# A change to a kernel

A Trainium2 kernel in Tile. Each change is traced through the code before it is run; then its result is given, and at the end why.

## The inputs

From the reference program:

~~~python
D_MODEL = 1024
BATCH = 1
SEQ = 1024
DEPTH = 2
N_A = DEPTH // 2
N_B = DEPTH - N_A
HEAD_DIM = 64
N_HEADS = D_MODEL // HEAD_DIM
N_META = 16
BLOCK = 128
PAD = BLOCK - N_META
D_DECAY_LORA = max(32, int(round(1.8 * D_MODEL ** 0.5 / 32)) * 32)
D_AAA_LORA = max(32, int(round(1.8 * D_MODEL ** 0.5 / 32)) * 32)
D_MV_LORA = max(32, int(round(1.3 * D_MODEL ** 0.5 / 32)) * 32)
D_GATE_LORA = max(32, int(round(0.6 * D_MODEL ** 0.8 / 32)) * 32)
D_FF = int(math.ceil(8 * D_MODEL / 3 / 256)) * 256
CONV_WIDTH = 3
GN_EPS = 64e-5
RMS_EPS = 1e-6
kernel_name = "yoco_rwkv7_stickbreaking_hybrid"
_drawn_inputs = setup_inputs
def setup_inputs(seed: int = 0) -> dict:
    key = jax.random.key(seed)
    ks = jax.random.split(key, 40)
    counter = iter(range(40))
    def nk():
        return ks[next(counter)]
    def nrm(shape, s):
        return jax.random.normal(nk(), shape, jnp.float32) * s
    def uni(shape, lo, hi):
        return jax.random.uniform(nk(), shape, jnp.float32, lo, hi)
    D, F2 = D_MODEL, 2 * D_FF
    nv = max(N_A - 1, 0)
    return {
        "x": nrm((BATCH, SEQ, D), 1.0),
        "meta_tokens": nrm((N_META, D), 1.0),
        "norm_mix_g": 1.0 + nrm((DEPTH, D), 0.02),
        "norm_ffn_g": 1.0 + nrm((DEPTH, D), 0.02),
        "ffn_up": nrm((DEPTH, D, F2), D ** -0.5),
        "ffn_conv_w": nrm((DEPTH, CONV_WIDTH, F2), CONV_WIDTH ** -0.5),
        "ffn_conv_b": nrm((DEPTH, F2), 0.01),
        "ffn_down": nrm((DEPTH, D_FF, D), D_FF ** -0.5),
        "rw_mix": uni((N_A, 6, D), 0.0, 1.0),
        "rw_wr": nrm((N_A, D, D), D ** -0.5),
        "rw_wk": nrm((N_A, D, D), D ** -0.5),
        "rw_wv": nrm((N_A, D, D), D ** -0.5),
        "rw_wo": nrm((N_A, D, D), D ** -0.5),
        "rw_w0": uni((N_A, D), -6.5, -1.0),
        "rw_w1": nrm((N_A, D, D_DECAY_LORA), D ** -0.5),
        "rw_w2": nrm((N_A, D_DECAY_LORA, D), 0.1 * D_DECAY_LORA ** -0.5),
        "rw_a0": nrm((N_A, D), 0.1),
        "rw_a1": nrm((N_A, D, D_AAA_LORA), D ** -0.5),
        "rw_a2": nrm((N_A, D_AAA_LORA, D), 0.1 * D_AAA_LORA ** -0.5),
        "rw_g1": nrm((N_A, D, D_GATE_LORA), D ** -0.5),
        "rw_g2": nrm((N_A, D_GATE_LORA, D), D_GATE_LORA ** -0.5),
        "rw_kk": 0.85 + nrm((N_A, D), 0.05),
        "rw_ka": 1.0 + nrm((N_A, D), 0.05),
        "rw_rk": nrm((N_A, N_HEADS, HEAD_DIM), 0.1),
        "rw_lnx_g": 1.0 + nrm((N_A, D), 0.02),
        "rw_lnx_b": nrm((N_A, D), 0.01),
        "rw_v0": 1.0 + nrm((nv, D), 0.1),
        "rw_v1": nrm((nv, D, D_MV_LORA), D ** -0.5),
        "rw_v2": nrm((nv, D_MV_LORA, D), 0.1 * D_MV_LORA ** -0.5),
        "kv_norm_g": 1.0 + nrm((D,), 0.02),
        "sb_wk": nrm((D, D), D ** -0.5),
        "sb_wv": nrm((D, D), D ** -0.5),
        "sb_wq": nrm((N_B, D, D), D ** -0.5),
        "sb_wo": nrm((N_B, D, D), D ** -0.5),
        "final_norm_g": 1.0 + nrm((D,), 0.02),
    }
def setup_inputs(seed=0):
    import zlib
    import numpy as np
    out = dict(_drawn_inputs(seed))
    spreads = {}
    factors = {'norm_ffn_g': 3.132,
     'ffn_conv_b': 6.061,
     'rw_w1': 8.0,
     'rw_w2': 8.0,
     'rw_lnx_g': 4.947,
     'rw_lnx_b': 8.0,
     'kv_norm_g': 16.108,
     'final_norm_g': 8.111}
    for name, (base, spread) in spreads.items():
        noise = np.random.default_rng([zlib.crc32(name.encode()), seed]).standard_normal(out[name].shape)
        drawn = base * np.exp(spread * noise) if base else spread * noise
        out[name] = __import__('jax').numpy.asarray(drawn.astype(out[name].dtype))
    for name, factor in factors.items():
        out[name] = (out[name] * factor).astype(out[name].dtype)
    return out
~~~

## The kernel

This version passes the check below. Parts that the changes do not touch are left out, as marked.

~~~python
import math
from contextlib import ExitStack
import concourse.bass as bass
import concourse.tile as tile
from concourse import mybir
from concourse.masks import make_identity
from concourse._compat import with_exitstack
F32 = mybir.dt.float32
F32R = mybir.dt.float32r
AF = mybir.ActivationFunctionType
ALU = mybir.AluOpType
AX = mybir.AxisListType
PSUM = bass.MemoryType.PSUM
DRAM = bass.MemoryType.DRAM
P = 128
D = 1024
KT = 8
NMETA = 16
SEQ = 1024
L = NMETA + SEQ
NP = 8
FF = 2816
NF = FF // P
KAPPA = math.exp(-0.5)
GN_EPS = 64e-5
RMS_EPS = 1e-6
TT = 104
NT = L // TT
SEGS = [(0, 528), (528, 512)]
CHUNKS3 = [(0, 348), (348, 346), (694, 346)]
SEG_OFF = {0: 16, 1: 0}
def halves(n):
    return [(0, n // 2), (n // 2, n // 2)]
@with_exitstack
def kernel_body(ctx: ExitStack, tc: tile.TileContext, a: dict, out: bass.AP, dbg=None, upto=99):
    nc = tc.nc
    mm = nc.tensor.matmul
    V = nc.vector
    S = nc.scalar
    G = nc.gpsimd
    cp = ctx.enter_context(tc.tile_pool(name="cp", bufs=1))
    wp = ctx.enter_context(tc.tile_pool(name="wp", bufs=2))
    mp = ctx.enter_context(tc.tile_pool(name="mp", bufs=1))
    dr = ctx.enter_context(tc.tile_pool(name="dr", bufs=1, space=DRAM))
    pp = ctx.enter_context(tc.tile_pool(name="pp", bufs=1, space=PSUM))
    def ps_d(name):
        return pp.tile([P, 512], F32, tag="d", bufs=3, name=name)
    def ps_a(name):
        return pp.tile([P, 512], F32, tag="a", bufs=2, name=name)
    def ps_c(name):
        return pp.tile([P, 512], F32, tag="c", bufs=2, name=name)
    def ps_y(name):
        return pp.tile([P, 512], F32, tag="y", bufs=1, name=name)
    def mtile(shape, name, dt=F32R):
        return mp.tile(shape, dt, tag="M", bufs=16, name=name)
    def f(ap):
        return ap.bitcast(F32)
    def copy_act(o, i, scale=1.0):
        S.activation(o, i, AF.Copy, scale=scale)
    ident = cp.tile([P, P], F32, name="ident")
    make_identity(nc, ident)
    ones = cp.tile([P, P], F32, name="ones")
    V.memset(ones, 1.0)
    blk = cp.tile([P, P], F32, name="blk")
# ... lines 65 to 67 left out
    sel2 = cp.tile([P, 2], F32, name="sel2")
# ... lines 69 to 71 left out
    blkm = cp.tile([P, P], F32, name="blkm")
# ... lines 73 to 77 left out
    def addp(name, ap2d, n):
        base[name] = sum(r[1] for r in rows)
        rows.append((ap2d, n))
# ... lines 81 to 99 left out
    pcol = cp.tile([P, nrows], F32, name="pcol")
    der = cp.tile([P, 56], F32, name="der")
    def pc(name, i):
        j = base[name] + i
        return pcol[:, j : j + 1]
    def load_params(pool):
        pos = 0
        ntile = (nrows + P - 1) // P
        tiles = []
        for i in range(ntile):
            t = pool.tile([P, P], F32, tag="prow", bufs=2, name=f"prow{i}")
# ... lines 111 to 125 left out
    def wprep(src, kt, m, name, gname=None, gi=0):
        wf = wp.tile([P, kt, m], F32, tag="wf", name=f"wf_{name}")
        nc.sync.dma_start(wf, src)
        if gname is not None:
            b0 = base[gname] + gi
            gb = pcol[:, b0 : b0 + kt].unsqueeze(2).broadcast_to([P, kt, m])
            G.tensor_tensor(wf, wf, gb, op=ALU.mult)
        wh = wp.tile([P, kt, m], F32R, tag="wh", name=f"wh_{name}")
        wl = wp.tile([P, kt, m], F32R, tag="wl", name=f"wl_{name}")
        copy_act(wh, wf)
        G.tensor_tensor(wl, wf, f(wh), op=ALU.subtract)
        return wh, wl
    def wview(w2d, m0, m):
        return w2d.rearrange("(t p) m -> p t m", p=P)[:, :, m0 : m0 + m]
    def dense(ps, W, X, n, c0, kts=None, m0=0, m=P, start=True, stop=True):
        wh, wl = W
        nk = len(X)
        for k in range(nk):
            xh, xl = X[k]
            mm(ps[0:m, 0:n], wh[:, k, m0 : m0 + m], xh[:, c0 : c0 + n], start=start and k == 0, stop=False)
            mm(ps[0:m, 0:n], wh[:, k, m0 : m0 + m], xl[:, c0 : c0 + n], start=False, stop=False)
            mm(ps[0:m, 0:n], wl[:, k, m0 : m0 + m], xh[:, c0 : c0 + n], start=False, stop=stop and k == nk - 1)
    small = ctx.enter_context(tc.tile_pool(name="small", bufs=2))
    def rsqrt_small(x, p, n, scale, eps, mx, name):
        xs = small.tile([P, 16], F32, tag="rx", name=f"rx_{name}")[0:p, 0:n]
# ... lines 151 to 154 left out
        r = small.tile([P, 16], F32, tag="rr", name=f"rr_{name}")[0:p, 0:n]
        t = small.tile([P, 16], F32, tag="rt", name=f"rt_{name}")[0:p, 0:n]
        S.activation(t, xs, AF.Sqrt)
        V.reciprocal(r, t)
        V.tensor_tensor(t, r, r, op=ALU.mult)
        V.tensor_tensor(t, t, xs, op=ALU.mult)
        V.tensor_scalar(t, t, -0.5, 1.5, op0=ALU.mult, op1=ALU.add)
        V.tensor_tensor(r, r, t, op=ALU.mult)
        return r
    def token_rep(rs, dst, name):
        for g0 in range(0, NT, 4):
            gn = min(4, NT - g0)
            ps = ps_a(f"rep_{name}{g0}")
            for i in range(gn):
                dg = small.tile([P, P], F32, tag="dg", name=f"dg_{name}{g0}{i}")
                V.tensor_scalar(dg[0:TT, 0:TT], ident[0:TT, 0:TT], rs[:, g0 + i : g0 + i + 1], None, op0=ALU.mult)
                mm(ps[:, i * TT : (i + 1) * TT], ones[0:TT, :], dg[0:TT, 0:TT], start=True, stop=True)
            copy_act(dst[:, g0 * TT : (g0 + gn) * TT], ps[:, 0 : gn * TT])
    rsrep = None
    xT_s = [dr.tile([P, L], F32, name=f"xT_s{i}") for i in range(KT)]
    hn_s = [dr.tile([P, L], F32, name=f"hn_s{i}") for i in range(KT)]
    r_s = [[dr.tile([P, n], F32, name=f"r_s{i}_{s}") for s, (o, n) in enumerate(SEGS)] for i in range(KT)]
    k_s = [[dr.tile([P, n], F32, name=f"k_s{i}_{s}") for s, (o, n) in enumerate(SEGS)] for i in range(KT)]
    y_s = [dr.tile([P, L], F32, name=f"y_s{i}") for i in range(KT)]
    o_s = [dr.tile([P, L], F32, name=f"o_s{i}") for i in range(KT)]
    with tc.tile_pool(name="p0", bufs=1) as p0:
        load_params(p0)
        x = a["x"][0]
        ss = p0.tile([P, 16], F32, name="ss0")
        xtok = []
        for i in range(NT):
            t = p0.tile([P, D], F32, tag="xtok", bufs=NT, name=f"xtok{i}")
# ... lines 187 to 191 left out
            sq = p0.tile([P, D], F32, tag="sq0", bufs=2, name=f"sq0{i}")
# ... lines 193 to 195 left out
        rep0 = p0.tile([P, L], F32, name="rep0")
        token_rep(rs0, rep0, "n0")
        for kt in range(KT):
            xT = p0.tile([P, L], F32, tag="xT", bufs=3, name=f"xT{kt}")
# ... lines 200 to 208 left out
            hn = p0.tile([P, L], F32, tag="hn", bufs=3, name=f"hn{kt}")
            V.scalar_tensor_tensor(hn, xT, pc("norm_mix_g", kt), rep0, op0=ALU.mult, op1=ALU.mult)
            nc.scalar.dma_start(hn_s[kt], hn)
    def rwkv(rp):
        NS = 528
        scanm = rp.tile([P, NS], F32, name="scanm")
# ... lines 215 to 217 left out
        maskA = rp.tile([P, 2, 64], F32, name="maskA")
        V.memset(maskA, 1.0)
        mask0 = rp.tile([64, 2, 32], F32, name="mask0")
# ... lines 221 to 229 left out
        xinit = rp.tile([P, 8, 32], F32, name="xinit")
# ... lines 231 to 236 left out
        st = [rp.tile([P, 64], F32, tag=f"S{p}", bufs=2, name=f"S0_{p}") for p in range(NP)]
        state = {p: None for p in range(NP)}
        def H(name, dt=F32):
            return rp.tile([P, NS], dt, tag="H", bufs=NH_BUFS, name=name)
        NH_BUFS = 13
        SUB = G
        def mixes(i, s):
            o, n = SEGS[s]
            X = []
            for kt in range(KT):
                hs = rp.tile([P, NS + 1], F32, tag="hs", bufs=2, name=f"hs{s}{i}{kt}")
                if o == 0:
                    V.memset(hs[:, 0:1], 0.0)
                    nc.sync.dma_start(hs[:, 1 : n + 1], hn_s[kt][:, 0:n])
                else:
                    nc.sync.dma_start(hs[:, 0 : n + 1], hn_s[kt][:, o - 1 : o + n])
                t = rp.tile([P, NS], F32, tag="mt", bufs=2, name=f"mt{s}{i}{kt}")[:, 0:n]
                S.activation(t, hs[:, 1 : n + 1], AF.Copy, scale=der[:, i * 8 + kt : i * 8 + kt + 1])
                V.scalar_tensor_tensor(t, hs[:, 0:n], pc("mix", i * 8 + kt), t, op0=ALU.mult, op1=ALU.add)
                xm = mtile([P, 2, NS], f"xm{s}{i}{kt}")
                copy_act(xm[:, 0, 0:n], t)
                G.tensor_tensor(xm[:, 1, 0:n], t, f(xm[:, 0, 0:n]), op=ALU.subtract)
                X.append((xm[:, 0, :], xm[:, 1, :]))
            return X
        def lora_in(s):
            o, n = SEGS[s]
            LW = rp.tile([P, 2, NS], F32R, tag="LW", name=f"LW{s}")
            GH = rp.tile([P, 2, NS], F32R, tag="GH", name=f"GH{s}")
            G3 = rp.tile([96, NS], F32R, tag="G3", name=f"G3{s}")
            for j, (mi, wn, fn) in enumerate(((1, "rw_w1", AF.Tanh), (4, "rw_a1", AF.Copy))):
                X = mixes(mi, s)
                W = wprep(wview(a[wn][0], 0, 64), KT, 64, f"l1{j}{s}")
                t = rp.tile([P, NS], F32, tag="mt", bufs=2, name=f"l1t{j}{s}")
                for c0, cn in halves(n):
                    ps = ps_d(f"l1p{j}{s}{c0}")
                    dense(ps, W, X, cn, c0, m=64)
                    S.activation(t[0:64, c0 : c0 + cn], ps[0:64, 0:cn], fn)
                copy_act(LW[0:64, j, 0:n], t[0:64, 0:n])
                V.tensor_tensor(LW[64:128, j, 0:n], t[0:64, 0:n], f(LW[0:64, j, 0:n]), op=ALU.subtract)
            X = mixes(5, s)
            W = wprep(wview(a["rw_g1"][0], 0, 128), KT, 128, f"g1{s}")
            t = rp.tile([P, NS], F32, tag="mt", bufs=2, name=f"g1t{s}")
            for c0, cn in halves(n):
                ps = ps_d(f"g1p{s}{c0}")
                dense(ps, W, X, cn, c0)
                S.activation(t[:, c0 : c0 + cn], ps[:, 0:cn], AF.Sigmoid)
            copy_act(GH[:, 0, 0:n], t[:, 0:n])
            V.tensor_tensor(GH[:, 1, 0:n], t[:, 0:n], f(GH[:, 0, 0:n]), op=ALU.subtract)
            W = wprep(wview(a["rw_g1"][0], 128, 32), KT, 32, f"g1b{s}")
            t = rp.tile([P, NS], F32, tag="mt", bufs=2, name=f"g1u{s}")
            for c0, cn in halves(n):
                ps = ps_d(f"g1q{s}{c0}")
                dense(ps, W, X, cn, c0, m=32)
                S.activation(t[0:32, c0 : c0 + cn], ps[0:32, 0:cn], AF.Sigmoid)
            copy_act(G3[0:32, 0:n], t[0:32, 0:n])
            copy_act(G3[64:96, 0:n], t[0:32, 0:n])
            V.tensor_tensor(G3[32:64, 0:n], t[0:32, 0:n], f(G3[0:32, 0:n]), op=ALU.subtract)
            return LW, GH, G3
        def proj_spill(mi, wn, dst, s):
            o, n = SEGS[s]
            X = mixes(mi, s)
            for p in range(NP):
                W = wprep(wview(a[wn][0], p * P, P), KT, P, f"{wn}{p}{s}")
                t = rp.tile([P, NS], F32, tag="mt", bufs=2, name=f"{wn}t{p}{s}")
                for c0, cn in halves(n):
                    ps = ps_d(f"{wn}p{p}{s}{c0}")
                    dense(ps, W, X, cn, c0)
                    V.tensor_copy(t[:, c0 : c0 + cn], ps[:, 0:cn])
                nc.sync.dma_start(dst[p][s], t[:, 0:n])
        def head_rs(sq, n, scale, eps, mx, name):
# ... lines 307 to 314 left out
            for h in range(2):
                bc = rp.tile([P, 3, 2, 64], F32, tag="bc", bufs=2, name=f"bc_{name}{h}")
# ... lines 317 to 328 left out
            return res
        def chunks(s):
            if s == 0:
                return [(8, 0, 16, 32)] + [(i, 16 + 64 * i, 64, 64) for i in range(8)]
            return [(i, 64 * i, 64, 64) for i in range(8)]
        def stage_d(p, s, X, lora, ctxd):
            o, n = SEGS[s]
            LW, GH, G3 = lora
            units = []
            def load():
                l2 = wp.tile([P, 4, P], F32, tag="wf", name=f"l2_{p}{s}")
                cs = slice(p * P, (p + 1) * P)
                for h in range(2):
                    nc.sync.dma_start(l2[64 * h : 64 * h + 64, 0, :], a["rw_w2"][0][:, cs])
                    nc.sync.dma_start(l2[64 * h : 64 * h + 64, 1, :], a["rw_a2"][0][:, cs])
                nc.sync.dma_start(l2[:, 2, :], a["rw_g2"][0][0:128, cs])
                for h in range(3):
                    nc.sync.dma_start(l2[32 * h : 32 * h + 32, 3, :], a["rw_g2"][0][128:160, cs])
                l2h = rp.tile([P, 4, P], F32R, tag="l2h", bufs=1, name=f"l2h_{p}{s}")
                l2l = rp.tile([P, 4, P], F32R, tag="l2l", bufs=1, name=f"l2l_{p}{s}")
                copy_act(l2h[:, 0:3, :], l2[:, 0:3, :])
                copy_act(l2h[0:96, 3, :], l2[0:96, 3, :])
                V.tensor_tensor(l2l[:, 0:3, :], l2[:, 0:3, :], f(l2h[:, 0:3, :]), op=ALU.subtract)
                V.tensor_tensor(l2h[64:96, 3, :], l2[64:96, 3, :], f(l2h[64:96, 3, :]), op=ALU.subtract)
                ctxd["l2"] = (l2h, l2l)
                ctxd["s"] = H(f"s{p}{s}")
                ctxd["a"] = H(f"a{p}{s}")
            def lora_wa(j, c0, cn):
                def go():
                    l2h, l2l = ctxd["l2"]
                    ps = ps_d(f"l2p{p}{s}{j}{c0}")
                    mm(ps[:, 0:cn], l2h[:, j, :], LW[:, j, c0 : c0 + cn], start=True, stop=False)
                    mm(ps[:, 0:cn], l2l[0:64, j, :], LW[0:64, j, c0 : c0 + cn], start=False, stop=True)
                    S.activation(
                        ctxd["s" if j == 0 else "a"][:, c0 : c0 + cn], ps[:, 0:cn], AF.Sigmoid,
                        bias=pc("w0" if j == 0 else "a0", p),
                    )
                return go
            def lora_g(c0, cn):
                def go():
                    l2h, l2l = ctxd["l2"]
                    if c0 == 0:
                        ctxd["g"] = H(f"g{p}{s}")
                    ps = ps_d(f"l2g{p}{s}{c0}")
                    mm(ps[:, 0:cn], l2h[:, 2, :], GH[:, 0, c0 : c0 + cn], start=True, stop=False)
                    mm(ps[:, 0:cn], l2h[:, 2, :], GH[:, 1, c0 : c0 + cn], start=False, stop=False)
                    mm(ps[:, 0:cn], l2l[:, 2, :], GH[:, 0, c0 : c0 + cn], start=False, stop=False)
                    mm(ps[:, 0:cn], l2h[0:96, 3, :], G3[:, c0 : c0 + cn], start=False, stop=True)
                    copy_act(ctxd["g"][:, c0 : c0 + cn], ps[:, 0:cn])
                return go
            def vproj(c0, cn):
                def go():
                    if c0 == 0:
                        ctxd["W"] = wprep(wview(a["rw_wv"][0], p * P, P), KT, P, f"wv{p}{s}")
                        ctxd["v"] = H(f"v{p}{s}")
                    ps = ps_d(f"vp{p}{s}{c0}")
                    dense(ps, ctxd["W"], X, cn, c0)
                    copy_act(ctxd["v"][:, c0 : c0 + cn], ps[:, 0:cn])
                return go
            hv = halves(n)
            units.append(load)
            for j in range(2):
                for c0, cn in hv:
                    units.append(lora_wa(j, c0, cn))
            for c0, cn in hv:
                units.append(vproj(c0, cn))
            for c0, cn in hv:
                units.append(lora_g(c0, cn))
            return units
        def stage_e(p, s, cd):
            o, n = SEGS[s]
            chs = chunks(s)
            nm = f"{p}{s}"
            k = H(f"k{nm}")
# ... lines 403 to 414 left out
            sq = H(f"sq{nm}")
# ... lines 416 to 421 left out
            V.tensor_scalar(sq[:, 0:n], av[:, 0:n], pc("ka", p), der[:, 48 + p : 49 + p], op0=ALU.mult, op1=ALU.add)
            G.tensor_tensor(k[:, 0:n], k[:, 0:n], sq[:, 0:n], op=ALU.mult)
            G.tensor_tensor(av[:, 0:n], kk[:, 0:n], av[:, 0:n], op=ALU.mult)
            BK = rp.tile([P, 1024], F32, tag="BK", bufs=1, name=f"BK{nm}")
            AR = mtile([P, 1024], f"AR{nm}", F32)
            sets = [(8, 64, off, BK, AR)]
            if s == 0:
                BK0 = rp.tile([P, 64], F32, tag="BK0", bufs=1, name=f"BK0{nm}")
                AR0 = rp.tile([P, 64], F32, tag="AR0", bufs=2, name=f"AR0{nm}")
# ... lines 431 to 433 left out
            pcs = rp.tile([P, 9], F32, tag="pcs", bufs=2, name=f"pcs{nm}")
            for nch, cl, o0, tb, tr in sets:
                def dv(t, h, nch=nch, cl=cl):
                    return t.rearrange("p (c h t) -> p c h t", c=nch, h=2)[:, :, h, 0:cl]
                def sv3(t, nch=nch, cl=cl, o0=o0):
                    return t[:, o0 : o0 + nch * cl].rearrange("p (c t) -> p c t", t=cl)
# ... lines 440 to 447 left out
                V.tensor_scalar(dv(tr, 0)[:, :, 0:1], sv3(kk)[:, :, 0:1], -1.0, None, op0=ALU.mult)
                ps0 = 0 if cl == 64 else 8
                V.tensor_copy(pcs[:, ps0 : ps0 + nch].unsqueeze(2), sv3(Pd)[:, :, cl - 1 : cl])
            V.scalar_tensor_tensor(r[:, 0:n], r[:, 0:n], pc("rk", p), k[:, 0:n], op0=ALU.mult, op1=ALU.mult)
            bv = H(f"bv{nm}")
            vc = sq
            for c0, cn in halves(n):
# ... lines 455 to 457 left out
                pm = ps_a(f"vm{nm}{c0}")
                mm(pm[:, 0:cn], blkm, v[:, c0 : c0 + cn], start=True, stop=True)
                V.tensor_tensor(vc[:, c0 : c0 + cn], v[:, c0 : c0 + cn], pm[:, 0:cn], op=ALU.subtract)
            Aa = rp.tile([P, 8, 2, 64], F32, tag="Aa", bufs=1, name=f"Aa{nm}")
            Ar = mtile([P, 8, 2, 64], f"Ar{nm}", F32)
            for c4 in range(0, 8, 4):
                for e in range(2):
# ... lines 465 to 475 left out
            if s == 0:
                Aa0 = rp.tile([64, 2, 32], F32, tag="Aa0", bufs=1, name=f"Aa0{nm}")
                Ar0 = rp.tile([64, 2, 32], F32, tag="Ar0", bufs=2, name=f"Ar0{nm}")
                for e in range(2):
                    rsl = slice(64 * e, 64 * e + 64)
                    ps = ps_a(f"A{nm}8{e}")
                    mm(ps[0:64, 0:64], BK0[rsl], AR0[rsl], start=True, stop=True)
                    for h, dst in ((0, Aa0), (1, Ar0)):
                        V.tensor_tensor(dst[:, e, :], ps[0:64, h * 32 : h * 32 + 32], mask0[:, h, :], op=ALU.mult)
            BKt = mtile([P, 8, 2, 64], f"BKt{nm}", F32)
            UV = mtile([P, 8, 2, 64], f"UV{nm}", F32)
            for e in range(2):
                rsl = slice(64 * e, 64 * e + 64)
                ps = ps_a(f"bt{nm}{e}")
                for c in range(8):
# ... lines 491 to 500 left out
            if s == 0:
                BKt0 = rp.tile([64, 2, 64], F32, tag="BKt0", bufs=2, name=f"BKt0{nm}")
                UV0 = rp.tile([64, 2, 64], F32, tag="UV0", bufs=2, name=f"UV0{nm}")
# ... lines 504 to 513 left out
            XT = rp.tile([P, 8, 64], F32, tag="XT", bufs=2, name=f"XT{nm}")
            KV = rp.tile([P, 8, 64], F32, tag="KV", bufs=2, name=f"KV{nm}")
            AD = dr.tile([4, 8, 32, 32], F32, tag="AD", bufs=2, name=f"AD{nm}")
            for q in range(4):
                e, b = q // 2, q % 2
                nc.sync.dma_start(
                    AD[q].rearrange("c j t -> j c t"), Aa[32 * q : 32 * q + 32, 0:8, e, 32 * b : 32 * b + 32]
                )
            AT = rp.tile([P, 32, 32], F32, tag="AT", bufs=1, name=f"AT{nm}")
            for g in range(4):
                nc.sync.dma_start(AT[32 * g : 32 * g + 32], AD.rearrange("q c j t -> (q c) j t"))
            XL = rp.tile([P, 8, 32], F32, tag="XL", bufs=1, name=f"XL{nm}")
            V.tensor_copy(XL, xinit)
            pr = rp.tile([P, 8, 32], F32, tag="prd", bufs=1, name=f"prd{nm}")
            def substitute(eng, X, A, tmp, nl, size):
                for j in range(size - 1):
                    ni = j // 4 + 1
                    w = size - 1 - j
                    shp = [nl, ni, w]
                    eng.tensor_tensor(
                        tmp[0:nl, 0:ni, 0:w], A[0:nl, j : j + 1, j + 1 : size].broadcast_to(shp),
                        X[0:nl, 0:ni, j : j + 1].broadcast_to(shp), op=ALU.mult,
                    )
                    eng.tensor_tensor(
                        X[0:nl, 0:ni, j + 1 : size], X[0:nl, 0:ni, j + 1 : size], tmp[0:nl, 0:ni, 0:w], op=ALU.add
                    )
            substitute(SUB, XL, AT, pr, P, 32)
            XD = dr.tile([4, 8, 32, 32], F32, tag="XD", bufs=2, name=f"XD{nm}")
# ... lines 542 to 544 left out
            X11 = rp.tile([P, 8, 32], F32, tag="x32", bufs=2, name=f"X11{nm}")
            X11t = rp.tile([P, 8, 32], F32, tag="x32", bufs=2, name=f"X11t{nm}")
            for q in range(4):
# ... lines 548 to 550 left out
                if b == 0:
                    nc.sync.dma_start(X11t[sl], XD[q].rearrange("c j t -> j c t"))
                    V.transpose(X11[sl].rearrange("p m t -> p (m t)"), X11t[sl].rearrange("p m t -> p (m t)"))
                else:
                    V.memset(XT[sl, :, 0:32], 0.0)
            ps = ps_a(f"G{nm}")
            for c in range(8):
# ... lines 558 to 563 left out
            GT = rp.tile([P, 8, 32], F32, tag="x32", bufs=2, name=f"GT{nm}")
# ... lines 565 to 575 left out
            for e in range(2):
                sl = slice(64 * e, 64 * e + 32)
                copy_act(XT[sl, :, 32:64], ps[sl, 0:256].rearrange("p (m t) -> p m t", t=32))
            if s == 0:
                XT0 = rp.tile([64, 32], F32, tag="XT0", bufs=2, name=f"XT0{nm}")
                KV0 = rp.tile([64, 64], F32, tag="KV0", bufs=2, name=f"KV0{nm}")
                AD0 = dr.tile([2, 32, 32], F32, tag="AD0", bufs=2, name=f"AD0{nm}")
                for e in range(2):
                    nc.sync.dma_start(AD0[e], Aa0[32 * e : 32 * e + 32, e, :])
                AT0 = rp.tile([8, 32, 32], F32, tag="AT", bufs=1, name=f"AT0{nm}")
                XL0 = rp.tile([8, 8, 32], F32, tag="XL", bufs=1, name=f"XL0{nm}")
                for g in range(4):
                    nc.sync.dma_start(AT0[2 * g : 2 * g + 2], AD0)
                    nc.sync.dma_start(XL0[2 * g : 2 * g + 2], xinit[32 * g : 32 * g + 2])
                pr0 = rp.tile([8, 8, 32], F32, tag="prd", bufs=1, name=f"prd0{nm}")
                substitute(G, XL0, AT0, pr0, 8, 16)
                XD0 = dr.tile([2, 32, 32], F32, tag="XD0", bufs=2, name=f"XD0{nm}")
                xdv = XD0.rearrange("e (i g) t -> g e i t", g=4)
                for g in range(4):
                    nc.sync.dma_start(xdv[g], XL0[2 * g : 2 * g + 2])
                nc.sync.dma_start(XT0, XD0.rearrange("e j t -> (e j) t"))
# ... lines 597 to 605 left out
            if s == 0:
# ... lines 607 to 610 left out
                copy_act(KV0, ps[0:64, 0:64])
            def get(slot):
                if slot == 8:
                    return AR0.rearrange("p (h t) -> p h t", h=2), Ar0, BKt0, UV0, XT0, KV0
                return (
                    AR[:, slot * 128 : slot * 128 + 128].rearrange("p (h t) -> p h t", h=2),
                    Ar[:, slot], BKt[:, slot], UV[:, slot], XT[:, slot], KV[:, slot],
                )
            return dict(get=get, pcs=pcs, bv=bv, g=cd["g"])
        def stage_c(p, s, ed, units):
            o, n = SEGS[s]
            nm = f"{p}{s}"
            y = H(f"y{nm}")
            chs = chunks(s)
            pcs = ed["pcs"]
            for ci, (slot, col, cr, C) in enumerate(chs):
                S0 = state[p]
                arv, Ar, BKt, UV, XT, KV = ed["get"](slot)
                if S0 is not None:
                    R = rp.tile([P, 64], F32, tag="R", bufs=2, name=f"R{nm}{slot}")
                    c1 = ps_c(f"c1{nm}{slot}")
                    for e in range(2):
                        es = slice(64 * e, 64 * e + 64)
                        mm(c1[es, 0:64], arv[es, 0, :], S0[es, :], start=True, stop=True)
                    V.tensor_tensor(R, c1[:, 0:64], KV, op=ALU.add)
                else:
                    R = KV
                c2 = ps_c(f"c2{nm}{slot}")
                for e in range(2):
                    us = slice(C * e, C * e + C)
                    mm(c2[us, 0:64], XT[us, 0:C], R[us, :], start=True, stop=True)
                V.tensor_copy(UV[0:C, 0, :], c2[0:C, 0:64])
                copy_act(UV[C : 2 * C, 1, :], c2[C : 2 * C, 0:64])
                c3 = ps_c(f"c3{nm}{slot}")
                for e in range(2):
                    es = slice(64 * e, 64 * e + 64)
                    mm(c3[es, 0:64], BKt[0 : 2 * C, e, :], UV[0 : 2 * C, e, :], start=True, stop=True)
                S1 = rp.tile([P, 64], F32, tag=f"S{p}", bufs=2, name=f"S{nm}{slot}")
                pcol_ = pcs[:, slot : slot + 1]
                if S0 is not None:
                    Sp = rp.tile([P, 64], F32, tag="Sp", bufs=2, name=f"Sp{nm}{slot}")
                    G.tensor_scalar(Sp, S0, pcol_, None, op0=ALU.mult)
                    V.scalar_tensor_tensor(S1, c3[:, 0:64], pcol_, Sp, op0=ALU.mult, op1=ALU.add)
                else:
                    V.tensor_scalar(S1, c3[:, 0:64], pcol_, None, op0=ALU.mult)
                yp = ps_y(f"yp{nm}{slot}")
                for e in range(2):
                    es = slice(64 * e, 64 * e + 64)
                    mm(
                        yp[es, 0:C], UV[0 : 2 * C, e, :], Ar[0 : 2 * C, e, 0:C], start=True, stop=S0 is None,
                    )
                    if S0 is not None:
                        mm(yp[es, 0:C], S0[es, :], arv[es, 1, :], start=False, stop=True)
                copy_act(y[:, col : col + cr], yp[:, 0:cr])
                state[p] = S1
                nu = (len(units) + len(chs) - 1 - ci) // (len(chs) - ci) if units else 0
                for _ in range(nu):
                    if units:
                        units.pop(0)()
            while units:
                units.pop(0)()
            return y
        def stage_f(p, s, ed, y):
            o, n = SEGS[s]
            nm = f"{p}{s}"
            sq = rp.tile([P, NS], F32, tag="mt", bufs=2, name=f"ysq{nm}")
            S.activation(sq[:, 0:n], y[:, 0:n], AF.Square)
            for pr, c0, cn in head_rs(sq, n, 1.0 / 64, GN_EPS, None, f"gn{nm}"):
                V.scalar_tensor_tensor(
                    y[:, c0 : c0 + cn], y[:, c0 : c0 + cn], pc("lnx_g", p), pr[:, 0:cn], op0=ALU.mult, op1=ALU.mult
                )
            V.scalar_tensor_tensor(
                y[:, 0:n], ed["bv"][:, 0:n], pc("lnx_b", p), y[:, 0:n], op0=ALU.add, op1=ALU.add
            )
            G.tensor_tensor(y[:, 0:n], y[:, 0:n], ed["g"][:, 0:n], op=ALU.mult)
            nc.sync.dma_start(y_s[p][:, o : o + n], y[:, 0:n])
        for s in range(2):
# ... lines 688 to 692 left out
            X = mixes(3, s)
            cds = [dict() for _ in range(NP)]
            eds = [None] * NP
            for p in range(2):
                for u in stage_d(p, s, X, lora, cds[p]):
                    u()
                eds[p] = stage_e(p, s, cds[p])
            for p in range(NP):
                units = stage_d(p + 2, s, X, lora, cds[p + 2]) if p + 2 < NP else []
                y = stage_c(p, s, eds[p], units)
                stage_f(p, s, eds[p], y)
                if p + 2 < NP:
                    eds[p + 2] = stage_e(p + 2, s, cds[p + 2])
    if upto >= 1:
        with tc.tile_pool(name="rp", bufs=1) as rp:
            rwkv(rp)
    def rest(tp):
        def T(name, dt=F32, shape=(P, L)):
            return tp.tile(list(shape), dt, tag="T", bufs=24, name=name)
        def split_load(src, name):
            X = []
            for kt in range(KT):
                t = mtile([P, L], f"{name}f{kt}", F32)
                nc.sync.dma_start(t, src[kt])
                hi = T(f"{name}h{kt}", F32R)
                lo = T(f"{name}l{kt}", F32R)
                copy_act(hi, t)
                V.tensor_tensor(lo, t, f(hi), op=ALU.subtract)
                X.append((hi, lo))
            return X
        def token_stats(h, name):
# ... lines 724 to 735 left out
            rep = cp.tile([P, L], F32, tag="rsrep", bufs=1, name=f"rsrep{name}")
            token_rep(r, rep, name)
            return rep
        def ffn(h, l, up):
            X = []
# ... lines 741 to 751 left out
            def col(j):
                return pcol[:, j : j + 1]
            for f0, fn in groups:
                act = []
                for fi in range(f0, f0 + fn):
# ... lines 757 to 762 left out
                    for c0, cn in CHUNKS3:
                        res = []
                        for j in range(2):
# ... lines 766 to 768 left out
                            u = up.tile([P, 350], F32, tag=f"u{j}", bufs=2, name=f"ut{l}{fi}{j}{c0}")
# ... lines 770 to 775 left out
                            t = up.tile([P, 348], F32, tag=f"t{j}", bufs=1, name=f"tt{l}{fi}{j}{c0}")[:, 0:cn]
# ... lines 777 to 793 left out
                for m2 in range(4):
                    W = wprep(wd[:, f0 : f0 + fn, m2 * 256 : m2 * 256 + 256], fn, 256, f"dn{l}{f0}{m2}")
# ... lines 796 to 803 left out
        Y = split_load(y_s, "y")
# ... lines 805 to 809 left out
        for m in range(KT):
            W = wprep(wview(a["rw_wo"][0], m * P, P), KT, P, f"wo{m}")
# ... lines 812 to 820 left out
        with tc.tile_pool(name="up0", bufs=1) as up:
# ... lines 822 to 833 left out
        with tc.tile_pool(name="up1", bufs=1) as up:
# ... lines 835 to 843 left out
        ps = ps_a("tsF")
# ... lines 845 to 859 left out
    def attention(tp, T, h, token_stats, split_load):
        X = []
# ... lines 862 to 868 left out
        PR = {"k": ("sb_wk", "kv_g", 0), "v": ("sb_wv", "kv_g", 0), "q": ("sb_wq", "norm_mix_g", 8)}
        def dense_units(p, cd):
            units = []
            def unit(nm, c0, cn):
                def go():
                    wn, gname, gi = PR[nm]
                    if c0 == 0:
                        w = a[wn] if nm != "q" else a[wn][0]
                        cd["W"] = wprep(wview(w, p * P, P), KT, P, f"{nm}{p}", gname, gi)
                        cd[nm] = T(f"{nm}f{p}")
                    ps = ps_d(f"{nm}ps{p}{c0}")
                    dense(ps, cd["W"], X, cn, c0)
                    dst = cd[nm] if nm == "q" else cd[nm][:, ::-1]
                    V.tensor_tensor(dst[:, c0 : c0 + cn], ps[:, 0:cn], rep[:, c0 : c0 + cn], op=ALU.mult)
                return go
# ... lines 884 to 887 left out
        def splits(p, cd):
            kf, qf, vf = cd["k"], cd["q"], cd["v"]
            KS = [T(f"KS{e}{p}", F32R) for e in range(2)]
            KL = T(f"KL{p}", F32R)
            QS = [T(f"QS{e}{p}", F32R) for e in range(2)]
# ... lines 893 to 900 left out
            VS = []
# ... lines 902 to 944 left out
        def group(p, e, ib, KS, KL, QS, VS, of):
# ... lines 946 to 997 left out
            tmp = tp.tile([64, 256], F32, tag="avt", bufs=2, name=f"avt{nm}")
# ... lines 999 to 1002 left out
        cds = [dict() for _ in range(NP)]
        for u in dense_units(0, cds[0]):
            u()
        for p in range(NP):
            KS, KL, QS, VS = splits(p, cds[p])
# ... lines 1008 to 1017 left out
        O = split_load_o(T, o_s)
        hn = []
        for m in range(KT):
            t = T(f"hb{m}")
            W = wprep(wview(a["sb_wo"][0], m * P, P), KT, P, f"so{m}")
# ... lines 1023 to 1029 left out
    def split_load_o(T, src):
        X = []
        for kt in range(KT):
            t = T(f"of_{kt}")
            nc.sync.dma_start(t, src[kt])
            hi = T(f"oh{kt}", F32R)
            lo = T(f"ol{kt}", F32R)
            copy_act(hi, t)
            V.tensor_tensor(lo, t, f(hi), op=ALU.subtract)
            X.append((hi, lo))
        return X
    if upto >= 3:
        with tc.tile_pool(name="tp", bufs=1) as tp:
            rest(tp)
    if dbg:
        for nm, lst in (("hn0", hn_s), ("r", r_s), ("k", k_s), ("yo", y_s), ("O", o_s)):
# ... lines 1046 to 1052 left out
_INS = [
# ... lines 1054 to 1058 left out
_OUTS = [((1, SEQ, D), "float32")]
def kernel(**inputs):
# ... lines 1061 to 1067 left out
    for name in _INS:
        arr = _np.ascontiguousarray(inputs[name])
        arrays[f"in_{name}_dram"] = arr
        args[name] = nc.dram_tensor(
# ... lines 1072 to 1074 left out
    for i, (shape, dtype) in enumerate(_OUTS):
        dt = _mybir.dt.from_np(_np.dtype(dtype))
        outs.append(nc.dram_tensor(f"out_{i}_dram", shape, dt, kind="ExternalOutput").ap())
# ... lines 1078 to 1082 left out
~~~

## The check

Each version is built for the chip and then run in the instruction-level simulator with its race detector on. The run must end, and the outputs must be finite and agree with the reference within bounds. A version can fail by a data race, a semaphore race, a deadlock, NaN or inf, wrong values, a read of memory that it has not written, or a refusal by the build. The simulator fills memory that was never written with NaN and refuses most reads of bytes that still belong to an earlier tile. Tile gives a tile its slot at its first write; tiles of one tag take their slots in the order in which the code first writes them, while other ready work may be reordered; a deadlock over slots is found when the kernel is built.

## Change 1, to the kernel above

~~~diff
--- before.py
+++ after.py
@@ -238,8 +238,8 @@
         state = {p: None for p in range(NP)}
         def H(name, dt=F32):
             return rp.tile([P, NS], dt, tag="H", bufs=NH_BUFS, name=name)
-        NH_BUFS = 13
-        SUB = G
+        NH_BUFS = 14
+        SUB = V
         def mixes(i, s):
             o, n = SEGS[s]
             X = []
@@ -335,24 +335,32 @@
             o, n = SEGS[s]
             LW, GH, G3 = lora
             units = []
+            cs = slice(p * P, (p + 1) * P)
             def load():
-                l2 = wp.tile([P, 4, P], F32, tag="wf", name=f"l2_{p}{s}")
-                cs = slice(p * P, (p + 1) * P)
+                l2 = wp.tile([P, 2, P], F32, tag="wf", name=f"l2_{p}{s}")
                 for h in range(2):
                     nc.sync.dma_start(l2[64 * h : 64 * h + 64, 0, :], a["rw_w2"][0][:, cs])
                     nc.sync.dma_start(l2[64 * h : 64 * h + 64, 1, :], a["rw_a2"][0][:, cs])
-                nc.sync.dma_start(l2[:, 2, :], a["rw_g2"][0][0:128, cs])
-                for h in range(3):
-                    nc.sync.dma_start(l2[32 * h : 32 * h + 32, 3, :], a["rw_g2"][0][128:160, cs])
-                l2h = rp.tile([P, 4, P], F32R, tag="l2h", bufs=1, name=f"l2h_{p}{s}")
-                l2l = rp.tile([P, 4, P], F32R, tag="l2l", bufs=1, name=f"l2l_{p}{s}")
-                copy_act(l2h[:, 0:3, :], l2[:, 0:3, :])
-                copy_act(l2h[0:96, 3, :], l2[0:96, 3, :])
-                V.tensor_tensor(l2l[:, 0:3, :], l2[:, 0:3, :], f(l2h[:, 0:3, :]), op=ALU.subtract)
-                V.tensor_tensor(l2h[64:96, 3, :], l2[64:96, 3, :], f(l2h[64:96, 3, :]), op=ALU.subtract)
+                l2h = rp.tile([P, 2, P], F32R, tag="l2h", bufs=2, name=f"l2h_{p}{s}")
+                l2l = rp.tile([P, 2, P], F32R, tag="l2l", bufs=2, name=f"l2l_{p}{s}")
+                copy_act(l2h, l2)
+                V.tensor_tensor(l2l, l2, f(l2h), op=ALU.subtract)
                 ctxd["l2"] = (l2h, l2l)
                 ctxd["s"] = H(f"s{p}{s}")
                 ctxd["a"] = H(f"a{p}{s}")
+            def loadg():
+                l2 = wp.tile([P, 2, P], F32, tag="wf", name=f"lg_{p}{s}")
+                nc.sync.dma_start(l2[:, 0, :], a["rw_g2"][0][0:128, cs])
+                for h in range(3):
+                    nc.sync.dma_start(l2[32 * h : 32 * h + 32, 1, :], a["rw_g2"][0][128:160, cs])
+                l2h = rp.tile([P, 2, P], F32R, tag="l2h", bufs=2, name=f"lgh_{p}{s}")
+                l2l = rp.tile([P, 2, P], F32R, tag="l2l", bufs=2, name=f"lgl_{p}{s}")
+                copy_act(l2h[:, 0, :], l2[:, 0, :])
+                copy_act(l2h[0:96, 1, :], l2[0:96, 1, :])
+                V.tensor_tensor(l2l[:, 0, :], l2[:, 0, :], f(l2h[:, 0, :]), op=ALU.subtract)
+                V.tensor_tensor(l2h[64:96, 1, :], l2[64:96, 1, :], f(l2h[64:96, 1, :]), op=ALU.subtract)
+                ctxd["lg"] = (l2h, l2l)
+                ctxd["g"] = H(f"g{p}{s}")
             def lora_wa(j, c0, cn):
                 def go():
                     l2h, l2l = ctxd["l2"]
@@ -366,14 +374,12 @@
                 return go
             def lora_g(c0, cn):
                 def go():
-                    l2h, l2l = ctxd["l2"]
-                    if c0 == 0:
-                        ctxd["g"] = H(f"g{p}{s}")
+                    l2h, l2l = ctxd["lg"]
                     ps = ps_d(f"l2g{p}{s}{c0}")
-                    mm(ps[:, 0:cn], l2h[:, 2, :], GH[:, 0, c0 : c0 + cn], start=True, stop=False)
-                    mm(ps[:, 0:cn], l2h[:, 2, :], GH[:, 1, c0 : c0 + cn], start=False, stop=False)
-                    mm(ps[:, 0:cn], l2l[:, 2, :], GH[:, 0, c0 : c0 + cn], start=False, stop=False)
-                    mm(ps[:, 0:cn], l2h[0:96, 3, :], G3[:, c0 : c0 + cn], start=False, stop=True)
+                    mm(ps[:, 0:cn], l2h[:, 0, :], GH[:, 0, c0 : c0 + cn], start=True, stop=False)
+                    mm(ps[:, 0:cn], l2h[:, 0, :], GH[:, 1, c0 : c0 + cn], start=False, stop=False)
+                    mm(ps[:, 0:cn], l2l[:, 0, :], GH[:, 0, c0 : c0 + cn], start=False, stop=False)
+                    mm(ps[:, 0:cn], l2h[0:96, 1, :], G3[:, c0 : c0 + cn], start=False, stop=True)
                     copy_act(ctxd["g"][:, c0 : c0 + cn], ps[:, 0:cn])
                 return go
             def vproj(c0, cn):
@@ -392,13 +398,15 @@
                     units.append(lora_wa(j, c0, cn))
             for c0, cn in hv:
                 units.append(vproj(c0, cn))
-            for c0, cn in hv:
-                units.append(lora_g(c0, cn))
-            return units
-        def stage_e(p, s, cd):
+            return units, [loadg] + [lora_g(c0, cn) for c0, cn in hv]
+        def stage_e(p, s, cd, ed):
             o, n = SEGS[s]
-            chs = chunks(s)
             nm = f"{p}{s}"
+            gen = stage_e_gen(p, s, cd, ed, n, nm)
+            def step():
+                next(gen, None)
+            return [step] * 7, [step] * 2
+        def stage_e_gen(p, s, cd, ed, n, nm):
             k = H(f"k{nm}")
             nc.sync.dma_start(k[:, 0:n], k_s[p][s])
             r = H(f"r{nm}")
@@ -412,6 +420,7 @@
             S.activation(Pd[:, 0:n], sv[:, 0:n], AF.Exp, scale=-KAPPA)
             iP = sv
             S.activation(iP[:, 0:n], sv[:, 0:n], AF.Exp, scale=KAPPA)
+            yield
             sq = H(f"sq{nm}")
             S.activation(sq[:, 0:n], k[:, 0:n], AF.Square, scale=pc("kk", p))
             kk = H(f"kk{nm}")
@@ -419,6 +428,7 @@
                 V.scalar_tensor_tensor(
                     kk[:, c0 : c0 + cn], k[:, c0 : c0 + cn], pc("kk", p), pr[:, 0:cn], op0=ALU.mult, op1=ALU.mult
                 )
+            yield
             V.tensor_scalar(sq[:, 0:n], av[:, 0:n], pc("ka", p), der[:, 48 + p : 49 + p], op0=ALU.mult, op1=ALU.add)
             G.tensor_tensor(k[:, 0:n], k[:, 0:n], sq[:, 0:n], op=ALU.mult)
             G.tensor_tensor(av[:, 0:n], kk[:, 0:n], av[:, 0:n], op=ALU.mult)
@@ -448,6 +458,7 @@
                 V.tensor_scalar(dv(tr, 0)[:, :, 0:1], sv3(kk)[:, :, 0:1], -1.0, None, op0=ALU.mult)
                 ps0 = 0 if cl == 64 else 8
                 V.tensor_copy(pcs[:, ps0 : ps0 + nch].unsqueeze(2), sv3(Pd)[:, :, cl - 1 : cl])
+            yield
             V.scalar_tensor_tensor(r[:, 0:n], r[:, 0:n], pc("rk", p), k[:, 0:n], op0=ALU.mult, op1=ALU.mult)
             bv = H(f"bv{nm}")
             vc = sq
@@ -458,6 +469,7 @@
                 pm = ps_a(f"vm{nm}{c0}")
                 mm(pm[:, 0:cn], blkm, v[:, c0 : c0 + cn], start=True, stop=True)
                 V.tensor_tensor(vc[:, c0 : c0 + cn], v[:, c0 : c0 + cn], pm[:, 0:cn], op=ALU.subtract)
+            yield
             Aa = rp.tile([P, 8, 2, 64], F32, tag="Aa", bufs=1, name=f"Aa{nm}")
             Ar = mtile([P, 8, 2, 64], f"Ar{nm}", F32)
             for c4 in range(0, 8, 4):
@@ -482,8 +494,20 @@
                     mm(ps[0:64, 0:64], BK0[rsl], AR0[rsl], start=True, stop=True)
                     for h, dst in ((0, Aa0), (1, Ar0)):
                         V.tensor_tensor(dst[:, e, :], ps[0:64, h * 32 : h * 32 + 32], mask0[:, h, :], op=ALU.mult)
+            XT = rp.tile([P, 8, 64], F32, tag="XT", bufs=2, name=f"XT{nm}")
+            KV = rp.tile([P, 8, 64], F32, tag="KV", bufs=2, name=f"KV{nm}")
+            AD = dr.tile([4, 8, 32, 32], F32, tag="AD", bufs=2, name=f"AD{nm}")
+            for q in range(4):
+                e, b = q // 2, q % 2
+                nc.sync.dma_start(
+                    AD[q].rearrange("c j t -> j c t"), Aa[32 * q : 32 * q + 32, 0:8, e, 32 * b : 32 * b + 32]
+                )
+            AT = rp.tile([P, 32, 32], F32, tag="AT", bufs=1, name=f"AT{nm}")
+            for g in range(4):
+                nc.sync.dma_start(AT[32 * g : 32 * g + 32], AD.rearrange("q c j t -> (q c) j t"))
+            yield
             BKt = mtile([P, 8, 2, 64], f"BKt{nm}", F32)
-            UV = mtile([P, 8, 2, 64], f"UV{nm}", F32)
+            UV = rp.tile([P, 8, 2, 64], F32, tag="UV", bufs=3, name=f"UV{nm}")
             for e in range(2):
                 rsl = slice(64 * e, 64 * e + 64)
                 ps = ps_a(f"bt{nm}{e}")
@@ -511,17 +535,7 @@
                 nc.tensor.transpose(ps[0:16, 0:P], vc[:, 0:16], ident)
                 for e in range(2):
                     copy_act(UV0[32 - 32 * e : 48 - 32 * e, e, :], ps[0:16, e * 64 : e * 64 + 64])
-            XT = rp.tile([P, 8, 64], F32, tag="XT", bufs=2, name=f"XT{nm}")
-            KV = rp.tile([P, 8, 64], F32, tag="KV", bufs=2, name=f"KV{nm}")
-            AD = dr.tile([4, 8, 32, 32], F32, tag="AD", bufs=2, name=f"AD{nm}")
-            for q in range(4):
-                e, b = q // 2, q % 2
-                nc.sync.dma_start(
-                    AD[q].rearrange("c j t -> j c t"), Aa[32 * q : 32 * q + 32, 0:8, e, 32 * b : 32 * b + 32]
-                )
-            AT = rp.tile([P, 32, 32], F32, tag="AT", bufs=1, name=f"AT{nm}")
-            for g in range(4):
-                nc.sync.dma_start(AT[32 * g : 32 * g + 32], AD.rearrange("q c j t -> (q c) j t"))
+            yield
             XL = rp.tile([P, 8, 32], F32, tag="XL", bufs=1, name=f"XL{nm}")
             V.tensor_copy(XL, xinit)
             pr = rp.tile([P, 8, 32], F32, tag="prd", bufs=1, name=f"prd{nm}")
@@ -553,29 +567,6 @@
                     V.transpose(X11[sl].rearrange("p m t -> p (m t)"), X11t[sl].rearrange("p m t -> p (m t)"))
                 else:
                     V.memset(XT[sl, :, 0:32], 0.0)
-            ps = ps_a(f"G{nm}")
-            for c in range(8):
-                for e in range(2):
-                    r0 = 64 * e
-                    mm(
-                        ps[r0 + 32 : r0 + 64, c * 32 : c * 32 + 32], Aa[r0 : r0 + 32, c, e, 32:64], X11[r0 : r0 + 32, c, :],
-                        start=True, stop=True,
-                    )
-            GT = rp.tile([P, 8, 32], F32, tag="x32", bufs=2, name=f"GT{nm}")
-            for e in range(2):
-                sl = slice(64 * e + 32, 64 * e + 64)
-                copy_act(GT[sl].rearrange("p m t -> p (m t)"), ps[sl, 0:256])
-            ps = ps_a(f"G2{nm}")
-            for c in range(8):
-                for e in range(2):
-                    r0 = 64 * e
-                    mm(
-                        ps[r0 : r0 + 32, c * 32 : c * 32 + 32], GT[r0 + 32 : r0 + 64, c, :], XT[r0 + 32 : r0 + 64, c, 32:64],
-                        start=True, stop=True,
-                    )
-            for e in range(2):
-                sl = slice(64 * e, 64 * e + 32)
-                copy_act(XT[sl, :, 32:64], ps[sl, 0:256].rearrange("p (m t) -> p m t", t=32))
             if s == 0:
                 XT0 = rp.tile([64, 32], F32, tag="XT0", bufs=2, name=f"XT0{nm}")
                 KV0 = rp.tile([64, 64], F32, tag="KV0", bufs=2, name=f"KV0{nm}")
@@ -594,6 +585,31 @@
                 for g in range(4):
                     nc.sync.dma_start(xdv[g], XL0[2 * g : 2 * g + 2])
                 nc.sync.dma_start(XT0, XD0.rearrange("e j t -> (e j) t"))
+            yield
+            ps = ps_a(f"G{nm}")
+            for c in range(8):
+                for e in range(2):
+                    r0 = 64 * e
+                    mm(
+                        ps[r0 + 32 : r0 + 64, c * 32 : c * 32 + 32], Aa[r0 : r0 + 32, c, e, 32:64], X11[r0 : r0 + 32, c, :],
+                        start=True, stop=True,
+                    )
+            GT = rp.tile([P, 8, 32], F32, tag="x32", bufs=2, name=f"GT{nm}")
+            for e in range(2):
+                sl = slice(64 * e + 32, 64 * e + 64)
+                copy_act(GT[sl].rearrange("p m t -> p (m t)"), ps[sl, 0:256])
+            ps = ps_a(f"G2{nm}")
+            for c in range(8):
+                for e in range(2):
+                    r0 = 64 * e
+                    mm(
+                        ps[r0 : r0 + 32, c * 32 : c * 32 + 32], GT[r0 + 32 : r0 + 64, c, :], XT[r0 + 32 : r0 + 64, c, 32:64],
+                        start=True, stop=True,
+                    )
+            for e in range(2):
+                sl = slice(64 * e, 64 * e + 32)
+                copy_act(XT[sl, :, 32:64], ps[sl, 0:256].rearrange("p (m t) -> p m t", t=32))
+            yield
             ps = ps_a(f"kv{nm}")
             for c in range(8):
                 for e in range(2):
@@ -616,7 +632,8 @@
                     AR[:, slot * 128 : slot * 128 + 128].rearrange("p (h t) -> p h t", h=2),
                     Ar[:, slot], BKt[:, slot], UV[:, slot], XT[:, slot], KV[:, slot],
                 )
-            return dict(get=get, pcs=pcs, bv=bv, g=cd["g"])
+            ed.update(get=get, pcs=pcs, bv=bv)
+            yield
         def stage_c(p, s, ed, units):
             o, n = SEGS[s]
             nm = f"{p}{s}"
@@ -670,7 +687,7 @@
             while units:
                 units.pop(0)()
             return y
-        def stage_f(p, s, ed, y):
+        def stage_f(p, s, ed, cd, y):
             o, n = SEGS[s]
             nm = f"{p}{s}"
             sq = rp.tile([P, NS], F32, tag="mt", bufs=2, name=f"ysq{nm}")
@@ -682,7 +699,7 @@
             V.scalar_tensor_tensor(
                 y[:, 0:n], ed["bv"][:, 0:n], pc("lnx_b", p), y[:, 0:n], op0=ALU.add, op1=ALU.add
             )
-            G.tensor_tensor(y[:, 0:n], y[:, 0:n], ed["g"][:, 0:n], op=ALU.mult)
+            G.tensor_tensor(y[:, 0:n], y[:, 0:n], cd["g"][:, 0:n], op=ALU.mult)
             nc.sync.dma_start(y_s[p][:, o : o + n], y[:, 0:n])
         for s in range(2):
             lora = lora_in(s)
@@ -692,17 +709,27 @@
                 continue
             X = mixes(3, s)
             cds = [dict() for _ in range(NP)]
-            eds = [None] * NP
-            for p in range(2):
-                for u in stage_d(p, s, X, lora, cds[p]):
+            eds = [dict() for _ in range(NP)]
+            ys = {}
+            Ds = [stage_d(p, s, X, lora, cds[p]) for p in range(NP)]
+            Es = [stage_e(p, s, cds[p], eds[p]) for p in range(NP)]
+            def run(us):
+                for u in us:
                     u()
-                eds[p] = stage_e(p, s, cds[p])
-            for p in range(NP):
-                units = stage_d(p + 2, s, X, lora, cds[p + 2]) if p + 2 < NP else []
-                y = stage_c(p, s, eds[p], units)
-                stage_f(p, s, eds[p], y)
-                if p + 2 < NP:
-                    eds[p + 2] = stage_e(p + 2, s, cds[p + 2])
+            run(Ds[0][0] + Es[0][0] + Ds[1][0] + Es[0][1] + Es[1][0] + Ds[2][0])
+            for t in range(NP):
+                side = []
+                if t >= 1:
+                    side.append(lambda t=t: stage_f(t - 1, s, eds[t - 1], cds[t - 1], ys[t - 1]))
+                if t + 1 < NP:
+                    side += Es[t + 1][1]
+                if t + 2 < NP:
+                    side += Es[t + 2][0]
+                side += Ds[t][1]
+                if t + 3 < NP:
+                    side += Ds[t + 3][0]
+                ys[t] = stage_c(t, s, eds[t], side)
+            stage_f(NP - 1, s, eds[NP - 1], cds[NP - 1], ys[NP - 1])
     if upto >= 1:
         with tc.tile_pool(name="rp", bufs=1) as rp:
             rwkv(rp)
~~~

### Trace

1. Hunks in order.
   - `NH_BUFS` goes 13 to 14, and `SUB` goes from `G` to `V`.
   - `stage_d`: `load` now holds only w2/a2. New `loadg` holds g2. Tags `l2h`/`l2l` become `[P, 2, P]` with bufs=2, and `g` is created in `loadg`. It returns two unit lists.
   - `stage_e` becomes a generator, split 7 + 2.
   - The `XT`/`KV`/`AD`/`AT` block moves ahead of `BKt`. `UV` leaves tag M for tag `UV`, bufs=3. The G/G2 block moves after the `XT0` block.
   - `ed.update` replaces the returned dict, and `stage_f` reads `cd["g"]`.
   - The driver loop interleaves `stage_f`, E and D units inside `stage_c`.

2. Do the generator's yields match `[step] * 7, [step] * 2`? They fall after iP, kk, pcs, vc, the AT loads, UV0, the XT0 block, G2 and `ed.update`: nine. Seven steps end after the XT0 block, and two more run G/G2 and then kv with `ed.update(get=get, pcs=pcs, bv=bv)`. The count fits.

3. Is every dictionary entry set before it is read?
   - Prologue: D0, E0[0], D1, E0[1], E1[0], D2. E0 has all nine steps before t=0, so `ed["pcs"]` exists.
   - t=0 side: E1[1], E2[0], D0[1], D3[0]. `stage_c` drains the list with `while units`, so E1 is complete before t=1, and D3's s, a, v exist before E3[0] at t=1.
   - t=1 side: f(0), E2[1], E3[0], D1[1], D4[0]. f(0) reads `cds[0]["g"]`, made by D0[1] at t=0.
   - t=6: f(5), E7[1], D6[1]. t=7: f(6), D7[1]. Then f(7) follows the loop.
   - `ys[t-1]` is set when the previous `stage_c` returns. All names exist in time.

4. `stage_e_gen` has no `chs` and no `o`. The printed lines of the stage use `sets`, `o0`, `off`, `n` and `nm`, never `chs` or `o`. Several lines of the stage are left out and cannot be checked; no printed line fails.

5. M tag, 16 slots. X holds 8 until its last `vproj`, leaving 8. Each pair takes AR, Ar, BKt.
   - At t=0, pairs 0 and 1 hold 6. E2[0] asks for AR (7), Ar (8), BKt (a ninth).
   - Is that a cycle? BKt of pair 2 waits for a tile of pair 0, released after the last chunk of `stage_c(0)`.
   - That chunk needs tags R, c, S0, Sp, the y bank and the H tile `y`, which chunk 0 has already written. None is first written by E, D or f units, so no same-tag order puts a blocked unit ahead of it.
   - The blocked copies may hold both `a` banks. `stage_c` uses only `ps_c` and `ps_y`, and f(t-1) and E[t+1][1], which may use `a`, come earlier in code order. The later chunks are ready work that may be scheduled past the blocked copy. The wait ends when `stage_c(t)` ends: delay, no cycle.

6. Other two-slot tags hit by a third pair.
   - `XT` of t+2 is first written in step 7 while XT of t and t+1 live. It waits for the last `c2` of `stage_c(t)`, with the same closure.
   - `pcs` of t+2 is written in step 3 and waits for the last `S1` of t. Only Pd stays held meanwhile.
   - `KV` of t+2 is first written in step 9, at t+1, after `stage_c(t)`.
   - AR0, Ar0, BKt0, UV0 and XT0 serve chunk 0 only, since `chunks(0)` begins with slot 8, and free early.
   - UV: three pairs, three slots.

7. Single-slot tags. `Aa` of t+1 is last needed in E[t+1][1] (G, and possibly kv, whose lines are left out). The side list puts that before E[t+2][0], so Aa of t+2 follows its release. BK is read no later than step 6 by what is printed. AT goes pair t, then AT0 of t, then the next pair: the old order. x32 holds X11 across one yield; GT reuses X11t's slot, and no other pair's x32 tile comes between.

8. H tag, 14 slots. Printed tiles per pair: s, a, v, k, r, sq, kk, bv, g, y, plus Pd, whose allocation is left out but which may be H.
   - Start of a middle t: y, bv, g of t-1; y, bv of t; bv of t+1; s, a, v of t+2: 9.
   - f(t-1) frees 3, leaving 6. E[t+2] adds k, r, Pd, sq, kk, bv: 12.
   - Even if pcs stalls Pd and BKt stalls sq, after the early releases there remain y, bv×3, Pd, sq; then g of t and s, a, v of t+3 make 10.
   - Should the tag fill before f(t-1) finishes, f needs no new printed H tile and completes. It closes under 14.

9. Operands of the new loads. `loadg` writes all of slot 0 and partitions 0:96 of slot 1. Matmuls read `l2h[:, 0, :]`, `l2l[:, 0, :]` and `l2h[0:96, 1, :]`, all written. Partitions 96 to 127 of slot 1 go unread. Rows 64:96 become the low part against G3's second high copy, the old product. `lora_wa` uses j = 0, 1 inside `[P, 2, P]`. Tag `l2h` alternates l2 and lg tiles, each consumed within its own unit list.

10. `SUB = V`: `substitute` multiplies two SBUF fp32 operands with broadcast steps on partitions from 0, legal on the Vector engine. Its read-after-write chain runs through `tmp` and `X`. The Trainium skill's Vector page says the drain does not make that safe without a semaphore; these are tracked tiles, so the dependency receives a wait.

11. Does the moved G/G2 block read finished data? G reads Aa (step 5) and X11 (step 7); G2 reads GT and `XT[..., 32:64]`, whose writers lie in or before step 7. The XT0 block now before it writes XT0, AD0, AT0, XL0, pr0, XD0, none read by G. The AD stores read Aa after its writers. Order is preserved.

12. Space. UV adds 3·4096 = 12288 bytes, H adds 2112; `l2h`/`l2l` stay at 4096 in total. Printed `rp` tiles sum to about 106,000 bytes. The later `tp` pool, live over the same outer pools, holds 24·4160 = 99840 for T and 2048 for `avt`; with at least 8384 in the printed `up` tiles, about 110,300. The enlarged pool is thus of the size the passing kernel already fits. Left-out `head_rs` lines prevent an exact total.

13. Weighing. Nothing printed reads unwritten bytes, and arithmetic is unchanged apart from the engine of one substitution. The riskiest access is the first write of BKt or XT of pair t+2 during `stage_c(t)`, with no free slot. It is closed by `c2`, `c3` and `yp` needing only tags private to `stage_c`. Residual risks are a slot cycle through left-out lines, then space. The forecast is a pass.

Verdict before the run: it passes the check (chance of passing: 80 in 100).

### Result

The version passed the check.

## Why change 1 passed

A near version deadlocked:

~~~text
DeadlockException: Deadlock detected!
Tile UV020_3412 (needed by I-3419, InstMemset from kernel.py::527) is waiting for a slot of tag 'UV0' of pool 'rp' (bufs=2); all of that tag's slots are held by UV000_2388, UV010_2797.
Tile l2h_10_2543 (needed by I-2545, InstActivation from kernel.py::59) is waiting for a slot of tag 'l2h' of pool 'rp' (bufs=1); all of that tag's slots are held by l2h_00_2134.
Tile wf_wv20_3037 (needed by I-3038, InstDMACopy from kernel.py::128) is waiting for a slot of tag 'wf' of pool 'wp' (bufs=2); all of that tag's slots are held by l2_10_2534, l2_20_3004.
[cut]
~~~

From that version to this one:

~~~diff
--- before.py
+++ after.py
@@ -336,22 +336,30 @@
             LW, GH, G3 = lora
             units = []
+            cs = slice(p * P, (p + 1) * P)
             def load():
-                l2 = wp.tile([P, 4, P], F32, tag="wf", name=f"l2_{p}{s}")
-                cs = slice(p * P, (p + 1) * P)
+                l2 = wp.tile([P, 2, P], F32, tag="wf", name=f"l2_{p}{s}")
                 for h in range(2):
                     nc.sync.dma_start(l2[64 * h : 64 * h + 64, 0, :], a["rw_w2"][0][:, cs])
                     nc.sync.dma_start(l2[64 * h : 64 * h + 64, 1, :], a["rw_a2"][0][:, cs])
-                nc.sync.dma_start(l2[:, 2, :], a["rw_g2"][0][0:128, cs])
-                for h in range(3):
-                    nc.sync.dma_start(l2[32 * h : 32 * h + 32, 3, :], a["rw_g2"][0][128:160, cs])
-                l2h = rp.tile([P, 4, P], F32R, tag="l2h", bufs=1, name=f"l2h_{p}{s}")
-                l2l = rp.tile([P, 4, P], F32R, tag="l2l", bufs=1, name=f"l2l_{p}{s}")
-                copy_act(l2h[:, 0:3, :], l2[:, 0:3, :])
-                copy_act(l2h[0:96, 3, :], l2[0:96, 3, :])
-                V.tensor_tensor(l2l[:, 0:3, :], l2[:, 0:3, :], f(l2h[:, 0:3, :]), op=ALU.subtract)
-                V.tensor_tensor(l2h[64:96, 3, :], l2[64:96, 3, :], f(l2h[64:96, 3, :]), op=ALU.subtract)
+                l2h = rp.tile([P, 2, P], F32R, tag="l2h", bufs=2, name=f"l2h_{p}{s}")
+                l2l = rp.tile([P, 2, P], F32R, tag="l2l", bufs=2, name=f"l2l_{p}{s}")
+                copy_act(l2h, l2)
+                V.tensor_tensor(l2l, l2, f(l2h), op=ALU.subtract)
                 ctxd["l2"] = (l2h, l2l)
                 ctxd["s"] = H(f"s{p}{s}")
                 ctxd["a"] = H(f"a{p}{s}")
+            def loadg():
+                l2 = wp.tile([P, 2, P], F32, tag="wf", name=f"lg_{p}{s}")
+                nc.sync.dma_start(l2[:, 0, :], a["rw_g2"][0][0:128, cs])
+                for h in range(3):
+                    nc.sync.dma_start(l2[32 * h : 32 * h + 32, 1, :], a["rw_g2"][0][128:160, cs])
+                l2h = rp.tile([P, 2, P], F32R, tag="l2h", bufs=2, name=f"lgh_{p}{s}")
+                l2l = rp.tile([P, 2, P], F32R, tag="l2l", bufs=2, name=f"lgl_{p}{s}")
+                copy_act(l2h[:, 0, :], l2[:, 0, :])
+                copy_act(l2h[0:96, 1, :], l2[0:96, 1, :])
+                V.tensor_tensor(l2l[:, 0, :], l2[:, 0, :], f(l2h[:, 0, :]), op=ALU.subtract)
+                V.tensor_tensor(l2h[64:96, 1, :], l2[64:96, 1, :], f(l2h[64:96, 1, :]), op=ALU.subtract)
+                ctxd["lg"] = (l2h, l2l)
+                ctxd["g"] = H(f"g{p}{s}")
             def lora_wa(j, c0, cn):
                 def go():
@@ -367,12 +375,10 @@
             def lora_g(c0, cn):
                 def go():
-                    l2h, l2l = ctxd["l2"]
-                    if c0 == 0:
-                        ctxd["g"] = H(f"g{p}{s}")
+                    l2h, l2l = ctxd["lg"]
                     ps = ps_d(f"l2g{p}{s}{c0}")
-                    mm(ps[:, 0:cn], l2h[:, 2, :], GH[:, 0, c0 : c0 + cn], start=True, stop=False)
-                    mm(ps[:, 0:cn], l2h[:, 2, :], GH[:, 1, c0 : c0 + cn], start=False, stop=False)
-                    mm(ps[:, 0:cn], l2l[:, 2, :], GH[:, 0, c0 : c0 + cn], start=False, stop=False)
-                    mm(ps[:, 0:cn], l2h[0:96, 3, :], G3[:, c0 : c0 + cn], start=False, stop=True)
+                    mm(ps[:, 0:cn], l2h[:, 0, :], GH[:, 0, c0 : c0 + cn], start=True, stop=False)
+                    mm(ps[:, 0:cn], l2h[:, 0, :], GH[:, 1, c0 : c0 + cn], start=False, stop=False)
+                    mm(ps[:, 0:cn], l2l[:, 0, :], GH[:, 0, c0 : c0 + cn], start=False, stop=False)
+                    mm(ps[:, 0:cn], l2h[0:96, 1, :], G3[:, c0 : c0 + cn], start=False, stop=True)
                     copy_act(ctxd["g"][:, c0 : c0 + cn], ps[:, 0:cn])
                 return go
@@ -393,5 +399,5 @@
             for c0, cn in hv:
                 units.append(vproj(c0, cn))
-            return units, [lora_g(c0, cn) for c0, cn in hv]
+            return units, [loadg] + [lora_g(c0, cn) for c0, cn in hv]
         def stage_e(p, s, cd, ed):
             o, n = SEGS[s]
@@ -711,5 +717,5 @@
                 for u in us:
                     u()
-            run(Ds[0][0] + Es[0][0] + Ds[1][0] + Es[1][0] + Es[0][1] + Ds[2][0])
+            run(Ds[0][0] + Es[0][0] + Ds[1][0] + Es[0][1] + Es[1][0] + Ds[2][0])
             for t in range(NP):
                 side = []
~~~

The easiest break is a slot held across later first writes, and two places keep it open.

First, `l2h`. The near version kept g2 in the bufs=1 tile of `load`, so `l2h_00` lived until `lora_g` of pair 0, inside `stage_c` of pair 0. `lora_wa` of pair 1 needs `l2h_10`, yet its `ps_d` tiles come earlier in code order than those of `lora_g` of pair 0. Each waits for the other. The message names this: `l2h_10_2543` waits while `l2h_00_2134` holds the slot; `l2_10_2534` then stays in `wf`. Now `loadg` loads g2 beside its readers, and `lora_wa` is the last reader of the `load` tile.

Second, the prologue. With `Es[1][0]` before `Es[0][1]`, `Aa` of pair 1 (bufs=1) waits for the G matmuls of pair 0, whose `ps_a` tile comes after pair 1's. That is likely a second cycle; the printed message does not name it, and either edit alone is not run. `Es[0][1] + Es[1][0]` removes it. `UV0`, held by pairs 0 and 1, is likely downstream: `stage_c` of pair 0 could not start.

The deciding rule, stated under the check above, is that first writes within a tag follow code order.

On a chip. No chip run of this version is shown, and a pass in the simulator leaves that open.

The trace in hindsight. The forecast was right. Step 7 covered the second place, by putting `Aa`'s last reader ahead of the next pair, but only for the side list; the prologue order, listed in step 3, was not tested for slots. Step 9 gave the `l2h` release one clause.

False, step 9: "Tag `l2h` alternates l2 and lg tiles". The order opens with l2 of pairs 0, 1, 2 and ends with lg of pairs 5, 6, 7. The conclusion survives, since each tile is consumed in its own list.

False for `GT`, step 11: "whose writers lie in or before step 7". `GT` is written in step 8, by the copies between G and G2. They precede G2 in the code, so the conclusion survives.

Steps 4, 6, 7, 8 and 12 rested partly on left-out lines. The pass settles their doubts on slots, `chs`/`o` and space. The recounted sums, 9 to 12 H tiles and about 106,000 bytes, agree.

To carry over. When pipeline stages of a Tile kernel are reordered, find each low-bufs tile's last reader, prologue included, and check that it needs no slot of a tag whose earlier first writes wait on that tile.
